# Reordering of the stage-0 pass: the adaLN partial sums and column production during the first half, and the evacuation of the Q/K projection accumulators before the last two head tiles

A Trainium2 kernel in Tile, reviewed for correctness before it was run.

## The reference

~~~python
import math
import jax, jax.numpy as jnp
from jax import lax
import numpy as np
D_MODEL = 1024
BATCH = 1
SEQ = 1024
DEPTH = 1
N_DIFF_HEADS = 4
DIFF_HEAD_DIM = 64
DIFF_WIDTH = N_DIFF_HEADS * 2 * DIFF_HEAD_DIM
N_MLA_HEADS = 4
MLA_NOPE_DIM = 128
MLA_ROPE_DIM = 64
MLA_QK_DIM = MLA_NOPE_DIM + MLA_ROPE_DIM
MLA_V_DIM = 128
MLA_Q_RANK = 384
MLA_KV_RANK = 256
MLA_WIDTH = N_MLA_HEADS * MLA_V_DIM
MIX_WIDTH = DIFF_WIDTH + MLA_WIDTH
IN_WIDTH = 3 * DIFF_WIDTH + MLA_Q_RANK + MLA_KV_RANK + MLA_ROPE_DIM
IN_SPLITS = [DIFF_WIDTH, 2 * DIFF_WIDTH, 3 * DIFF_WIDTH,
             3 * DIFF_WIDTH + MLA_Q_RANK, 3 * DIFF_WIDTH + MLA_Q_RANK + MLA_KV_RANK]
D_FF = -(-8 * D_MODEL // (3 * 256)) * 256
N_MOD = 6
Q_BLOCK = 128
ROPE_THETA = 10000.0
EPS = 1e-6
kernel_name = "hybrid_diffattn_mla_adaln_block"
def rms_norm(x, g):
    xf = x.astype(jnp.float32)
    y = xf * lax.rsqrt(jnp.mean(xf * xf, axis=-1, keepdims=True) + EPS)
    return (y * g.astype(jnp.float32)).astype(x.dtype)
def apply_rope(x, cos, sin):
    half = x.shape[-1] // 2
    x1, x2 = x[..., :half], x[..., half:]
    return jnp.concatenate([x1 * cos - x2 * sin, x1 * sin + x2 * cos], axis=-1)
def _scores(q, k, start, end, scale):
    s = jnp.einsum('bqhd,bkhd->bhqk', q[:, start:end], k[:, :end],
                   preferred_element_type=jnp.float32)
    return s * scale
def diff_attention(q1, q2, k1, k2, v, lam, slopes):
    S = q1.shape[1]
    scale = DIFF_HEAD_DIM ** -0.5
    outs = []
    for start in range(0, S, Q_BLOCK):
        end = start + Q_BLOCK
        rel = jnp.arange(start, end)[:, None] - jnp.arange(end)[None, :]
        causal = rel >= 0
        alibi = -slopes[:, None, None] * rel.astype(jnp.float32)[None]
        s1 = jnp.where(causal, _scores(q1, k1, start, end, scale) + alibi, -jnp.inf)
        s2 = jnp.where(causal, _scores(q2, k2, start, end, scale) + alibi, -jnp.inf)
        p = jax.nn.softmax(s1, axis=-1) - lam * jax.nn.softmax(s2, axis=-1)
        outs.append(jnp.einsum('bhqk,bkhd->bqhd', p.astype(v.dtype), v[:, :end]))
    return jnp.concatenate(outs, axis=1)
def causal_attention(q, k, v, scale):
    S = q.shape[1]
    outs = []
    for start in range(0, S, Q_BLOCK):
        end = start + Q_BLOCK
        causal = (jnp.arange(start, end)[:, None] - jnp.arange(end)[None, :]) >= 0
        s = jnp.where(causal, _scores(q, k, start, end, scale), -jnp.inf)
        p = jax.nn.softmax(s, axis=-1)
        outs.append(jnp.einsum('bhqk,bkhd->bqhd', p.astype(v.dtype), v[:, :end]))
    return jnp.concatenate(outs, axis=1)
def hybrid_mixer(h, w_in, lq1, lk1, lq2, lk2, g_diff_out, g_q_lat, w_q_up,
                 g_kv_lat, w_kv_up, w_out, cos, sin, lambda_init):
    B, S, _ = h.shape
    proj = h @ w_in
    dq, dk, dv, q_lat, kv_lat, k_rope = jnp.split(proj, IN_SPLITS, axis=-1)
    dq = dq.reshape(B, S, N_DIFF_HEADS, 2, DIFF_HEAD_DIM)
    dk = dk.reshape(B, S, N_DIFF_HEADS, 2, DIFF_HEAD_DIM)
    dv = dv.reshape(B, S, N_DIFF_HEADS, 2 * DIFF_HEAD_DIM)
    lam = (jnp.exp(jnp.sum(lq1.astype(jnp.float32) * lk1.astype(jnp.float32)))
           - jnp.exp(jnp.sum(lq2.astype(jnp.float32) * lk2.astype(jnp.float32)))
           + lambda_init)
    slopes = 2.0 ** (-8.0 * jnp.arange(1, N_DIFF_HEADS + 1, dtype=jnp.float32) / N_DIFF_HEADS)
    o_diff = diff_attention(dq[..., 0, :], dq[..., 1, :], dk[..., 0, :], dk[..., 1, :],
                            dv, lam, slopes)
    o_diff = rms_norm(o_diff, g_diff_out) * (1.0 - lambda_init)
    q = (rms_norm(q_lat, g_q_lat) @ w_q_up).reshape(B, S, N_MLA_HEADS, MLA_QK_DIM)
    q_nope, q_pe = q[..., :MLA_NOPE_DIM], q[..., MLA_NOPE_DIM:]
    q_pe = apply_rope(q_pe, cos[:, None, :], sin[:, None, :])
    kv = (rms_norm(kv_lat, g_kv_lat) @ w_kv_up).reshape(B, S, N_MLA_HEADS, MLA_NOPE_DIM + MLA_V_DIM)
    k_nope, v = kv[..., :MLA_NOPE_DIM], kv[..., MLA_NOPE_DIM:]
    k_pe = apply_rope(k_rope, cos, sin)
    k_pe = jnp.broadcast_to(k_pe[:, :, None, :], (B, S, N_MLA_HEADS, MLA_ROPE_DIM))
    q_full = jnp.concatenate([q_nope, q_pe], axis=-1)
    k_full = jnp.concatenate([k_nope, k_pe], axis=-1)
    o_mla = causal_attention(q_full, k_full, v, MLA_QK_DIM ** -0.5)
    merged = jnp.concatenate([o_diff.reshape(B, S, DIFF_WIDTH),
                              o_mla.reshape(B, S, MLA_WIDTH)], axis=-1)
    return merged @ w_out
def swiglu(h, w_gate, w_up, w_down):
    return (jax.nn.silu(h @ w_gate) * (h @ w_up)) @ w_down
def setup_inputs(seed: int = 0) -> dict:
    key = jax.random.key(seed)
    ks = jax.random.split(key, 24)
    f32 = jnp.float32
    def w(k, fan_in, fan_out, mult=1.0):
        return jax.random.normal(k, (DEPTH, fan_in, fan_out), f32) * (fan_in ** -0.5) * mult
    def gain(k, n):
        return 1.0 + 0.1 * jax.random.normal(k, (DEPTH, n), f32)
    gate_offset = jnp.repeat(jnp.array([0.0, 0.0, 1.0, 0.0, 0.0, 1.0], f32), D_MODEL)
    return {
        "x": jax.random.normal(ks[0], (BATCH, SEQ, D_MODEL), f32),
        "c": jax.random.normal(ks[1], (BATCH, D_MODEL), f32),
        "w_ada": w(ks[2], D_MODEL, N_MOD * D_MODEL, 0.1),
        "b_ada": 0.02 * jax.random.normal(ks[3], (DEPTH, N_MOD * D_MODEL), f32) + gate_offset[None],
        "g_mix": gain(ks[4], D_MODEL),
        "w_in": w(ks[5], D_MODEL, IN_WIDTH),
        "lambda_q1": 0.1 * jax.random.normal(ks[6], (DEPTH, DIFF_HEAD_DIM), f32),
        "lambda_k1": 0.1 * jax.random.normal(ks[7], (DEPTH, DIFF_HEAD_DIM), f32),
        "lambda_q2": 0.1 * jax.random.normal(ks[8], (DEPTH, DIFF_HEAD_DIM), f32),
        "lambda_k2": 0.1 * jax.random.normal(ks[9], (DEPTH, DIFF_HEAD_DIM), f32),
        "g_diff_out": gain(ks[10], 2 * DIFF_HEAD_DIM),
        "g_q_lat": gain(ks[11], MLA_Q_RANK),
        "w_q_up": w(ks[12], MLA_Q_RANK, N_MLA_HEADS * MLA_QK_DIM),
        "g_kv_lat": gain(ks[13], MLA_KV_RANK),
        "w_kv_up": w(ks[14], MLA_KV_RANK, N_MLA_HEADS * (MLA_NOPE_DIM + MLA_V_DIM)),
        "w_out": w(ks[15], MIX_WIDTH, D_MODEL),
        "g_ffn": gain(ks[16], D_MODEL),
        "w_ffn_gate": w(ks[17], D_MODEL, D_FF),
        "w_ffn_up": w(ks[18], D_MODEL, D_FF),
        "w_ffn_down": w(ks[19], D_FF, D_MODEL),
        "g_final": 1.0 + 0.1 * jax.random.normal(ks[20], (D_MODEL,), f32),
    }
def reference(x, c, w_ada, b_ada, g_mix, w_in, lambda_q1, lambda_k1, lambda_q2, lambda_k2,
              g_diff_out, g_q_lat, w_q_up, g_kv_lat, w_kv_up, w_out, g_ffn,
              w_ffn_gate, w_ffn_up, w_ffn_down, g_final):
    S = x.shape[1]
    inv_freq = ROPE_THETA ** (-jnp.arange(0, MLA_ROPE_DIM, 2, dtype=jnp.float32) / MLA_ROPE_DIM)
    ang = jnp.arange(S, dtype=jnp.float32)[:, None] * inv_freq[None, :]
    cos = jnp.cos(ang).astype(x.dtype)
    sin = jnp.sin(ang).astype(x.dtype)
    c_act = jax.nn.silu(c)
    for l in range(DEPTH):
        lambda_init = 0.8 - 0.6 * math.exp(-0.3 * l)
        mod = c_act @ w_ada[l] + b_ada[l]
        sh_a, sc_a, g_a, sh_f, sc_f, g_f = jnp.split(mod[:, None, :], N_MOD, axis=-1)
        h = rms_norm(x, g_mix[l]) * (1.0 + sc_a) + sh_a
        x = x + g_a * hybrid_mixer(h, w_in[l], lambda_q1[l], lambda_k1[l], lambda_q2[l],
                                   lambda_k2[l], g_diff_out[l], g_q_lat[l], w_q_up[l],
                                   g_kv_lat[l], w_kv_up[l], w_out[l], cos, sin, lambda_init)
        h = rms_norm(x, g_ffn[l]) * (1.0 + sc_f) + sh_f
        x = x + g_f * swiglu(h, w_ffn_gate[l], w_ffn_up[l], w_ffn_down[l])
    return rms_norm(x, g_final)
_drawn_inputs = setup_inputs
def setup_inputs(seed=0):
    import zlib
    import numpy as np
    out = dict(_drawn_inputs(seed))
    spreads = {}
    factors = {'lambda_q1': 200.0,
     'lambda_k2': 200.0,
     'g_q_lat': 6.939,
     'g_kv_lat': 4.117,
     'lambda_k1': 8.0}
    for name, (base, spread) in spreads.items():
        noise = np.random.default_rng([zlib.crc32(name.encode()), seed]).standard_normal(out[name].shape)
        drawn = base * np.exp(spread * noise) if base else spread * noise
        out[name] = __import__('jax').numpy.asarray(drawn.astype(out[name].dtype))
    for name, factor in factors.items():
        out[name] = (out[name] * factor).astype(out[name].dtype)
    return out
~~~

## The kernel before

This version passed the check below.

Parts that the change does not touch are left out, as marked.

~~~python
from contextlib import ExitStack
import numpy as np
import concourse.bass as bass
import concourse.tile as tile
from concourse import mybir
F32 = mybir.dt.float32
F32R = mybir.dt.float32r
AF = mybir.ActivationFunctionType
ALU = mybir.AluOpType
P = 128
S = 1024
D = 1024
KT = 8
NF = 22
EPS = 1e-6
SLOPES = [0.25, 0.0625, 0.015625, 0.00390625]
MLA_SCALE = 192 ** -0.5
NBUF = 49
LT = 4
PD = 1
DSP = 2
ALLOW = [(0, 'rope'), (12, ('qup', 2)), (25, None)]
SPILL = 'gpsimd'
DS = 4
ND = 2
LA = 5
PUMP = (1, 1)
LC = 1
KEEP = [(n, (0, b)) for n in ("qn", "kn", "qp") for b in range(2)]
LEAD = 2
COMB = lambda h, i: i < 5 or i%2
ND0 = 3
WOE = [('vector', 'gpsimd', None), ('vector', 'gpsimd', None), ('vector', 'gpsimd', None), ('vector', 'gpsimd', None), ('gpsimd', 'vector', None), ('gpsimd', 'vector', None), ('gpsimd', 'vector', None), ('gpsimd', 'vector', None)]
WOL = {-9: 0, -8: 1, -7: 2, -3: 3, 2: 5, 4: 7}
WOD = {1: [0], 3: [1], 5: [2]}
AL = {6: 0, 7: 2}
FILL0 = (1, 1, 1, 1)
LEAD2 = 4
GSP = 'gpsimd'
AHEAD = 4
DN = 4
LV = 2
NFILL = 20
GQ = 18
GK = 3
LA0 = 2
QRE = 'gpsimd'
ORD0 = [(1, 1), (0, 1), (0, 2), (1, 2), (0, 2), (0, 0), (0, 0), (0, 0), (1, 0), (1, 0), (1, 0), (1, 0)]
IT0 = (0, 4, 1, 2, 3, 5, 6, 7)
NLATE = 1
class Stream:
# ... lines 52 to 63 left out
    def load(self, n=1):
        for _ in range(n):
            if self.d < len(self.items):
                self.items[self.d][0]()
                self.d += 1
    def pump(self, n=1):
        for _ in range(n):
            if self.p >= self.end:
# ... lines 72 to 78 left out
    def need(self, name):
        self.end = max(self.end, self.index[name] + 1)
        while self.p <= self.index[name]:
            self.pump()
def emit(ctx, tc, a, out, dbg=None, rec=None):
    nc = rec or tc.nc
    con = ctx.enter_context(tc.tile_pool(name="con", bufs=1))
    sp = ctx.enter_context(tc.tile_pool(name="sp", bufs=1))
    sm = ctx.enter_context(tc.tile_pool(name="sm", bufs=1))
    pp = ctx.enter_context(tc.tile_pool(name="pp", bufs=1, space=bass.MemoryType.PSUM))
    dr = ctx.enter_context(tc.tile_pool(name="dr", bufs=1, space=bass.MemoryType.DRAM))
# ... lines 90 to 93 left out
    def slot(shape, dt, name):
# ... lines 95 to 97 left out
        return sp.tile([P] + list(shape), dt, name=n, tag="s", bufs=NBUF)
    def psd():
        return pp.tile([P, 2, 512], F32, name=nm("psd"), tag="d", bufs=ND)
    def psb():
        return pp.tile([P, 512], F32, name=nm("psb"), tag="b", bufs=8 - 2 * ND)
    def small(w, name, bufs=6):
        return sm.tile([P, w], F32, name=nm(name), tag=name, bufs=bufs)
# ... lines 105 to 111 left out
    def defer(n, fn):
        deferred.append([n, fn])
    def tick():
        for e in deferred:
            e[0] -= 1
# ... lines 117 to 120 left out
    def flush():
        while deferred:
            tick()
    pinned = [True]
    def pn(ins):
# ... lines 126 to 137 left out
    ident = con.tile([P, P], F32, name="ident")
    nc.scalar.dma_start(out=ident, in_=a["ident"])
    ones = con.tile([P, P], F32, name="ones")
    nc.vector.memset(ones, 1.0)
    mhalf = con.tile([P, 8], F32, name="mhalf")
    nc.vector.memset(mhalf, -0.5)
    warm = con.tile([P, 1], F32, name="warm")
    nc.scalar.activation(warm, ones[:, 0:1], AF.Silu)
    V = con.tile([P, 78], F32, name="V")
    V1 = con.tile([P, 48], F32, name="V1")
    cact = con.tile([P, 8], F32, name="cact")
    acol = con.tile([P, 2, 8], F32, name="acol")
    fcol = con.tile([P, 2, 8], F32, name="fcol")
    g08 = con.tile([P, 1], F32, name="g08")
    rsd = con.tile([P, 4, 8], F32, name="rsd")
    rs1 = con.tile([P, 4, 8], F32, name="rs1")
    neglam = con.tile([P, 1], F32, name="neglam")
# ... lines 155 to 173 left out
    W = {}
    CHUNKS = {0: 1, 1: 1, 2: 2, 4: 2, 6: 2}
# ... lines 176 to 183 left out
    def ada_kt(k, kt):
        n = CHUNKS[k]
        per = 4 // n
        return adar[k, kt // per][:, kt % per, :]
    def ada_sum(k, kts):
        w = 256 * CHUNKS[k]
        if 0 in kts:
            adac[k] = (psb(), slot([512], F32, "acc"))
        ps, acc = adac[k]
        for kt in kts:
            src = ada_kt(k, kt)
            c = cact[:, kt:kt + 1]
            if kt == 0:
                pn(nc.vector.tensor_scalar(out=ps[:, 0:w], in0=src, scalar1=c, scalar2=None, op0=ALU.mult))
            else:
                o = acc if kt == 7 else ps
                pn(nc.vector.scalar_tensor_tensor(out=o[:, 0:w], in0=src, scalar=c, in1=ps[:, 0:w], op0=ALU.mult, op1=ALU.add))
    def acol_of(k, n, sc, sh):
        ac = acol[:, 0, k:k + n]
        pn(nc.vector.tensor_tensor(out=ac, in0=sc, in1=V1[:, 8 + k:8 + k + n], op=ALU.add))
        pn(nc.vector.tensor_tensor(out=acol[:, 1, k:k + n], in0=sh, in1=V[:, 8 + k:8 + k + n], op=ALU.add))
        pn(nc.vector.tensor_tensor(out=ac, in0=ac, in1=V[:, 56 + k:56 + k + n], op=ALU.mult))
    def ada_cols(k):
        n = CHUNKS[k]
        ps, acc = adac.pop(k)
        for s in range(2 * n):
            pn(mm(ps[:, s:s + 1], lhsT=acc[:, s * 128:(s + 1) * 128], rhs=ones[:, 0:1], start=True, stop=True))
        sc = ps[:, 0:2 * n].rearrange("p (k s) -> p s k", s=2)
        return lambda: acol_of(k, n, sc[:, 0, :], sc[:, 1, :])
    raws = {}
    def witem(st, name, src, shape, eng=None, split_=None, view=None):
        def dma():
            raws[name] = slot(shape, F32, "raw")
            ld(out=raws[name], in_=src)
        def prep():
            hi = slot(shape, F32R, "whi")
            lo = slot(shape, F32R, "wlo")
            split(raws[name], hi, lo, eng)
            W[name] = (hi, lo)
            del raws[name]
        st.add(name, dma, prep)
    st = Stream(5)
    win = a["w_in"]
    raww = {}
    def load_w(k):
        raww[k] = slot([1024], F32, "raw")
        pn(ld(out=raww[k], in_=win[k * P:(k + 1) * P, 0:1024]))
    def whi(k, eng=None):
        W["s0", k] = (slot([1024], F32R, "whi"), slot([1024], F32R, "wlo"))
        if eng:
            pn(eng.tensor_copy(W["s0", k][0], raww[k]))
        else:
            pn(nc.scalar.copy(W["s0", k][0], raww[k]))
    def wlo(k):
        hi, lo = W["s0", k]
        sub(nc.gpsimd, lo, raww.pop(k), f(hi))
    load_x(0)
    load_x(1)
    load_ada(0, 0)
    load_x(2)
    load_x(3)
    load_ada(0, 1)
    load_ada(1, 0)
    load_w(0)
    load_ada(1, 1)
    load_w(1)
    for c in (2, 4, 6):
        for q in range(4):
            load_ada(c, q)
        load_w(c)
        load_w(c + 1)
    for t in range(4, 8):
        st.add(("x", t), lambda t=t: load_x(t), lambda t=t: x_norm(t))
    accs = {}
    def ada_items(sec, done):
        its = []
        for kt in range(8):
            def dma(kt=kt):
                raws[("ad", sec, kt)] = slot([1024], F32, "adr")
                ld(out=raws[("ad", sec, kt)], in_=a["w_ada"][kt * P:(kt + 1) * P, sec * 1024:(sec + 1) * 1024])
            def prep(kt=kt):
                src = raws.pop(("ad", sec, kt))
                c = cact[:, kt:kt + 1]
                if kt == 0:
                    accs[sec] = slot([1024], F32, "acc")
                    nc.vector.tensor_scalar(out=accs[sec], in0=src, scalar1=c, scalar2=None, op0=ALU.mult)
                else:
                    nc.vector.scalar_tensor_tensor(out=accs[sec], in0=src, scalar=c, in1=accs[sec],
                                                   op0=ALU.mult, op1=ALU.add)
                if kt == 7:
                    acc = accs.pop(sec)
                    defer(3, lambda: done(acc))
            its.append((("ad", sec, kt), dma, prep))
        return its
    gbc = {}
    def row_bc(sec):
        def dma():
            raws[("gb", sec)] = slot([1024], F32, "gbr")
            ld(out=raws[("gb", sec)], in_=a["b_ada"][0:1, sec * 1024:(sec + 1) * 1024].to_broadcast([P, 1024]))
        def done(acc):
            g = slot([1024], F32, "gbc")
            br = raws.pop(("gb", sec))
            for n in range(2):
                ps = psb()
                pin(mm(ps, lhsT=ones, rhs=acc[:, n * 512:(n + 1) * 512], start=True, stop=True))
                nc.vector.tensor_tensor(out=g[:, n * 512:(n + 1) * 512], in0=ps, in1=br[:, n * 512:(n + 1) * 512], op=ALU.add)
            gbc[sec] = g
        its = ada_items(sec, done)
        return its[:6] + [(("gb", sec), dma, lambda: None)] + its[6:]
    def col_sec(sec, fin):
        def done(acc):
            ps = psb()
            for j in range(8):
                pin(mm(ps[:, j:j + 1], lhsT=acc[:, j * 128:(j + 1) * 128], rhs=ones[:, 0:1], start=True, stop=True))
            fin(ps)
        return ada_items(sec, done)
    def fin_scf(ps):
        nc.vector.tensor_tensor(out=fcol[:, 0, :], in0=ps[:, 0:8], in1=V1[:, 32:40], op=ALU.add)
        nc.vector.tensor_tensor(out=fcol[:, 0, :], in0=fcol[:, 0, :], in1=V[:, 64:72], op=ALU.mult)
    def fin_shf(ps):
        nc.vector.tensor_tensor(out=fcol[:, 1, :], in0=ps[:, 0:8], in1=V[:, 32:40], op=ALU.add)
    def load_tabs():
        raws["rope"] = slot([8, 2, 64], F32, "rope")
        ld(out=raws["rope"], in_=a["rope"])
    for it in row_bc(2):
        st.add(*it)
    for q in range(4):
        witem(st, ("dv", q), win[q * 256:(q + 1) * 256, 1024:1536].rearrange("(k p) n -> p k n", p=P), [2, 512], nc.gpsimd)
    for it in col_sec(4, fin_scf):
        st.add(*it)
    for q in range(4):
        witem(st, ("lq", q), win[q * 256:(q + 1) * 256, 1536:1920].rearrange("(k p) n -> p k n", p=P), [2, 384])
    for q in range(3):
        n = 3 if q < 2 else 2
        witem(st, ("lk", q), win[q * 384:q * 384 + n * 128, 1920:2240].rearrange("(k p) n -> p k n", p=P), [n, 320])
    st.add("rope", load_tabs, lambda: None)
    for k in range(3):
        witem(st, ("qup", k), a["w_q_up"][k * P:(k + 1) * P, :], [768], nc.gpsimd)
    for k in range(2):
        witem(st, ("kvup", k), a["w_kv_up"][k * P:(k + 1) * P, :], [1024], nc.gpsimd)
    st3 = Stream(2)
    for it in col_sec(3, fin_shf):
        st3.add(*it)
    def x_norm(t):
        junk = slot([1024], F32, "junk")
        ss = small(1, "ss")
        pn(nc.scalar.activation(junk, xr[t], AF.Square, accum_out=ss))
        r = rstd_of(ss, D)
        pn(nc.vector.tensor_scalar(out=xr[t], in0=xr[t], scalar1=r, scalar2=None, op0=ALU.mult))
    hT = {}
    hps = {}
    def h_T(hf, k):
        ps = hps[hf, k] = psb()
        for t in range(4):
            pn(nc.tensor.transpose(ps[:, t * 128:(t + 1) * 128], xr[hf * 4 + t][:, k * 128:(k + 1) * 128], ident))
    def h_split(hf, k):
        ps = hps.pop((hf, k))
        if k % 2 == 0:
            hT[hf, k // 2] = (slot([2, 512], F32R, "hh"), slot([2, 512], F32R, "hl"))
        hi, lo = (z[:, k % 2, :] for z in hT[hf, k // 2])
        pn(nc.scalar.activation(ps, ps, AF.Identity, scale=acol[:, 0, k:k + 1], bias=acol[:, 1, k:k + 1]))
        split(ps, hi, lo)
    def h_op(hf, k):
        hi, lo = hT[hf, k // 2]
        return hi[:, k % 2, :], lo[:, k % 2, :]
    def mm3(o, A, B, start, stop):
        (ah, al), (bh, bl) = A, B
        mm(o, lhsT=ah, rhs=bh, start=start, stop=False)
        mm(o, lhsT=ah, rhs=bl, start=False, stop=False)
        mm(o, lhsT=al, rhs=bh, start=False, stop=stop)
    scr = {}
    def scratch(name, shape):
        scr[name] = dr.tile(shape, F32, name="scr_" + name)
    scratch("q", [4, 2, 2, P, 512])
    scratch("k", [4, 2, 2, P, 512])
    scratch("dv", [4, 2, P, 2, 4, 128])
    scratch("mv", [4, 2, P, 2, 4, 128])
    scratch("qn", [4, 2, P, 2, 512])
    scratch("kn", [4, 2, P, 2, 512])
    scratch("qp", [2, 2, P, 2, 512])
    def evac(ps, scale, hi, lo):
        if scale == 1.0:
            nc.scalar.copy(hi, ps)
            sub(nc.vector, lo, ps, f(hi))
        else:
            nc.scalar.activation(hi, ps, AF.Copy, scale=scale)
            nc.vector.scalar_tensor_tensor(out=lo, in0=ps, scalar=scale, in1=f(hi), op0=ALU.mult, op1=ALU.subtract)
    def evac_qk(ps, m, hf):
        E = slot([2, 512], F32R, "E")
        h = m % 4
        evac(ps, -0.125 / SLOPES[h] if m < 4 else 1.0, E[:, 0, :], E[:, 1, :])
        def spill():
            q = scr["q" if m < 4 else "k"][h, hf].rearrange("l p t -> p l t")
            nc.scalar.dma_start(out=q, in_=f(E))
        defer(DS, spill)
    def s0_pass(tgt, ms, hf, k, z):
        h = h_op(hf, k)
        w = W["s0", k]
        for m, o in zip(ms, tgt):
            pn(mm(o, lhsT=w[z == 2][:, m * 128:(m + 1) * 128], rhs=h[z == 1], start=(k == 0 and z == 0), stop=(k == 7 and z == 2)))
    def g1(hf, between, then):
        d = [psd() for _ in range(2)]
        tgt = [d[m // 2][:, m % 2, :] for m in range(4)] + [psb(), psb()]
        for k in range(8):
            for z in range(3):
                s0_pass(tgt, range(6), hf, k, z)
                between(k, z)
        last = []
        for m in range(6, 8):
            d2 = psb()
            last.append(d2)
            for k in range(8):
                for z in range(3):
                    s0_pass([d2], [m], hf, k, z)
            for e in ((4, 5, 0), (1, 2, 3))[m - 6]:
                evac_qk(tgt[e], e, hf)
                tick()
                st.pump(1)
            then(m)
        for m in range(6, 8):
            evac_qk(last[m - 6], m, hf)
            tick()
    for t in range(4):
        x_norm(t)
    ps0 = psd()
    def ada0(kts):
        for s in range(2):
            for kt in kts:
                pn(mm(ps0[:, s, 0:1], lhsT=ada_kt(0, kt)[:, s * 128:(s + 1) * 128], rhs=cact[:, kt:kt + 1], start=kt == 0, stop=kt == 7))
    ada0(range(4))
    h_T(0, 0)
    ada0(range(4, 8))
    ada_sum(1, range(2))
    acol_of(0, 1, ps0[:, 0, 0:1], ps0[:, 1, 0:1])
    whi(0, nc.gpsimd)
    wlo(0)
    ada_sum(1, range(2, 4))
    h_split(0, 0)
    ada_sum(1, range(4, 8))
    whi(1)
    wlo(1)
    def g1_0(k, z):
        if z == 0 and k < 7:
            if k in (3, 5):
                ada_cols(k + 1)()
            h_T(0, k + 1)
            if k in (3, 5):
                h_split(0, k + 1)
        if k == 0 and z == 1:
            ada_cols(1)()
            h_split(0, 1)
            ada_sum(2, range(8))
            whi(2)
            wlo(2)
            whi(3)
            wlo(3)
        if k == 1 and z == 2:
            ada_cols(2)()
            h_split(0, 2)
        if z == 1 and k in (2, 4, 6):
            h_split(0, k + 1)
        if k in (2, 4) and z == 1:
            ada_sum(k + 2, range(8))
            for j in (k + 2, k + 3):
                whi(j)
                wlo(j)
        if k == 6 and z == 1:
            st.ahead = 5
            st.allow(("ad", 2, 3))
            st.need(("x", 7))
    def g1_0t(m):
        if m == 6:
            h_T(1, 0)
            h_split(1, 0)
    def g1_1(k, z):
        if k < 7:
            if z == 0:
                h_T(1, k + 1)
                h_split(1, k + 1)
        if z == 2:
            st.pump(2)
    g1(0, g1_0, g1_0t)
    pinned[0] = False
    st.ahead = 4
    st.allow(("dv", 3))
    g1(1, g1_1, lambda m: None)
    st.need(("dv", 3))
    st.allow(("lk", 2))
    vt = {}
    def evac_v(ps, name, t):
        if t % 2 == 0:
            vt[name] = (slot([4, 2, 128], F32R, "vh"), slot([4, 2, 128], F32R, "vl"))
        hi, lo = vt[name]
        evac(ps.rearrange("p (h d) -> p h d", h=4), 1.0, hi[:, :, t % 2, :], lo[:, :, t % 2, :])
        if t % 2 == 0:
            return
        def spill():
            u = t - 1
            for l, z in ((0, hi), (1, lo)):
                nc.scalar.dma_start(out=scr[name][:, u // 4, :, l, u % 4:u % 4 + 2, :].rearrange("h p t d -> p h (t d)"),
                                    in_=f(z).rearrange("p h t d -> p h (t d)"))
        defer(DS, spill)
    ql = {}
    kvl = {}
    KB = {}
    lat = {}
    def lat_q(t):
        d = psb()
        for k in range(8):
            A = [z[:, (t % 4) * 128:(t % 4 + 1) * 128] for z in h_op(t // 4, k)]
            mm3(d[:, 0:384], A, [z[:, k % 2, :] for z in W["lq", k // 2]], k == 0, k == 7)
        n = slot([384], F32, "latq")
        ss = small(1, "ssq")
        nc.scalar.activation(n, d[:, 0:384], AF.Square, accum_out=ss)
        nc.scalar.activation(n, d[:, 0:384], AF.Copy, scale=rstd_of(ss, 384))
        lat["q", t] = n
    def lat_k(t):
        d = psb()
        for k in range(8):
            A = [z[:, (t % 4) * 128:(t % 4 + 1) * 128] for z in h_op(t // 4, k)]
            mm3(d[:, 0:320], A, [z[:, k % 3, :] for z in W["lk", k // 3]], k == 0, k == 7)
        n = slot([640], F32, "latk")
        ss = small(1, "ssk")
        nc.scalar.activation(n[:, 0:256], d[:, 0:256], AF.Square, accum_out=ss)
        rk = rstd_of(ss, 256)
        cs = raws["rope"][:, t, 0, :]
        sn = raws["rope"][:, t, 1, :]
        x = n[:, 512:576]
        nc.scalar.copy(x, d[:, 256:320])
        e = nc.gpsimd
        e.tensor_tensor(out=n[:, 384:448], in0=x, in1=cs, op=ALU.mult)
        e.tensor_tensor(out=n[:, 448:480], in0=x[:, 32:64], in1=sn[:, 0:32], op=ALU.mult)
        e.tensor_tensor(out=n[:, 480:512], in0=x[:, 0:32], in1=sn[:, 32:64], op=ALU.mult)
        for u in range(2):
            e.tensor_tensor(out=n[:, 256 + 64 * u:320 + 64 * u], in0=n[:, 384:448], in1=n[:, 448:512], op=ALU.add)
        nc.vector.tensor_scalar(out=n[:, 0:256], in0=d[:, 0:256], scalar1=rk, scalar2=None, op0=ALU.mult)
        lat["k", t] = n
    def lat_T(kind, hf):
        dst, n, col = (ql, 3, 72) if kind == "q" else (kvl, 2, 75)
        pair = None
        for c in range(3):
            ps = psb()
            for t in range(4):
                nc.tensor.transpose(ps[:, t * 128:(t + 1) * 128], lat[kind, hf * 4 + t][:, c * 128:(c + 1) * 128], ident)
            if c == 0:
                pair = (slot([2, 512], F32R, "lh"), slot([2, 512], F32R, "ll"))
            if c < 2:
                hi, lo = (z[:, c, :] for z in pair)
            else:
                t = slot([2, 512], F32R, "lx")
                hi, lo = t[:, 0, :], t[:, 1, :]
            if c < n:
                gcol = V[:, col + c:col + c + 1]
                nc.scalar.activation(hi, ps, AF.Copy, scale=gcol)
                nc.vector.scalar_tensor_tensor(out=lo, in0=ps, scalar=gcol, in1=f(hi), op0=ALU.mult, op1=ALU.subtract)
                dst[hf, c] = (hi, lo)
            else:
                evac(ps, 1.0, hi, lo)
                KB[hf] = t
    op = {}
    def evac_E(ps, scale, name, idx):
        E = slot([2, 512], F32R, "E")
        evac(ps, scale, E[:, 0, :], E[:, 1, :])
        if (name, idx) in KEEP:
            op[(name,) + idx] = E
        else:
            defer(DS, lambda: sd(out=scr[name][idx], in_=f(E)))
    def up_feat(hf, h, name):
        d = psb()
        if name == "qn":
            n, c0, src, key = 3, h * 192, ql, "qup"
        else:
            n, c0, src, key = 2, h * 256, kvl, "kvup"
        for k in range(n):
            mm3(d, [z[:, c0:c0 + 128] for z in W[key, k]], src[hf, k], k == 0, k == n - 1)
        evac_E(d, -1.0 if name == "qn" else 1.0, name, (h, hf))
        tick()
    qr = {}
    def up_qpe(hf):
        for tt in range(4):
            if tt % 2 == 0:
                d = psb()
            o = d[:, (tt % 2) * 256:(tt % 2) * 256 + 256]
            for k in range(3):
                A = [z[:, tt * 128:(tt + 1) * 128] for z in ql[hf, k]]
                B = [z.rearrange("p (h c) -> p h c", c=192)[:, :, 128:192] for z in W["qup", k]]
                mm3(o, A, B, k == 0, k == 2)
            t = hf * 4 + tt
            n = slot([2, 2, 4, 64], F32, "qrt")
            x = o.rearrange("p (h c) -> p h c", c=64)
            cs = raws["rope"][:, t, 0, :].unsqueeze(1).to_broadcast([P, 4, 64])
            sn = raws["rope"][:, t, 1, :]
            t1, t2 = n[:, 0, 0], n[:, 0, 1]
            nc.vector.tensor_tensor(out=t1, in0=x, in1=cs, op=ALU.mult)
            nc.vector.tensor_tensor(out=t2[:, :, 0:32], in0=x[:, :, 32:64],
                                    in1=sn[:, 0:32].unsqueeze(1).to_broadcast([P, 4, 32]), op=ALU.mult)
            nc.vector.tensor_tensor(out=t2[:, :, 32:64], in0=x[:, :, 0:32],
                                    in1=sn[:, 32:64].unsqueeze(1).to_broadcast([P, 4, 32]), op=ALU.mult)
            r = slot([4, 2, 64], F32, "qr")
            getattr(nc, QRE).tensor_tensor(out=r, in0=t1.unsqueeze(2).to_broadcast([P, 4, 2, 64]),
                                    in1=t2.unsqueeze(2).to_broadcast([P, 4, 2, 64]), op=ALU.add)
            qr[hf, tt] = r
    def up_qpe_T(hf):
        for hp in range(2):
            E = slot([2, 512], F32R, "qp")
            for b in range(2):
                d = psb()
                for tt in range(4):
                    nc.tensor.transpose(d[:, tt * 128:(tt + 1) * 128],
                                        qr[hf, tt][:, hp * 2 + b].rearrange("p u c -> p (u c)"), ident)
                nc.scalar.activation(E[:, b, :], d, AF.Copy, scale=-1.0)
                nc.vector.scalar_tensor_tensor(out=E[64:128, b, :], in0=d[64:128], scalar=-1.0, in1=f(E[64:128, b, :]),
                                               op0=ALU.mult, op1=ALU.subtract)
            if ("qp", (hp, hf)) in KEEP:
                op["qp", hp, hf] = E
            else:
                defer(DS, lambda hp=hp, E=E: sd(out=scr["qp"][hp, hf], in_=f(E)))
            tick()
    def up_v(hf, tt):
        d = psb()
        for k in range(2):
            A = [z[:, tt * 128:(tt + 1) * 128] for z in kvl[hf, k]]
            B = [z.rearrange("p (h c) -> p h c", c=256)[:, :, 128:256] for z in W["kvup", k]]
            mm3(d, A, B, k == 0, k == 1)
        evac_v(d, "mv", hf * 4 + tt)
        tick()
    tabs = con.tile([P, 2, 1024], F32, name="tabs")
    pin(ld(out=tabs, in_=a["tabs"]))
    lam = slot([256], F32, "lam")
    ld(out=lam, in_=a["lam"].to_broadcast([P, 256]))
    lsum = small(2, "lsum")
    lj = slot([64], F32, "lj")
    for u in range(2):
        nc.vector.tensor_tensor_reduce(out=lj, in0=lam[:, u * 128:u * 128 + 64], in1=lam[:, u * 128 + 64:u * 128 + 128],
                                       op0=ALU.mult, op1=ALU.add, scale=1.0, scalar=0.0, accum_out=lsum[:, u:u + 1])
    nc.scalar.activation(lsum, lsum, AF.Exp)
    nc.vector.tensor_tensor(out=neglam, in0=lsum[:, 0:1], in1=lsum[:, 1:2], op=ALU.subtract)
    nc.vector.tensor_scalar(out=neglam, in0=neglam, scalar1=-1.0, scalar2=-0.2, op0=ALU.mult, op1=ALU.add)
    st2 = Stream(2)
    def row_item(key, src, sec, eng=nc.gpsimd, leng=None, heng=None):
        def dma():
            raws[key] = slot([1024], F32, "raw")
            ld(out=raws[key], in_=src)
        def prep():
            r = raws.pop(key)
            hi = slot([1024], F32R, "dhi")
            lo = slot([1024], F32R, "dlo")
            eng.tensor_tensor(out=r, in0=r, in1=gbc[sec], op=ALU.mult)
            split(r, hi, lo, leng, heng)
            W[key] = (hi, lo)
        st2.add(key, dma, prep)
    def down_item(fi):
        row_item(("down", fi), a["w_down"][fi * P:(fi + 1) * P, :], 5)
    def g_item(fi):
        witem(st2, ("g", fi), scr["g"][fi], [1024])
    for k in range(8):
        row_item(("wo", k), a["w_out"][k * P:(k + 1) * P, :], 2, *(e and getattr(nc, e) for e in WOE[k]))
    def ops_items(kind, c):
        key = (kind, c)
# ... lines 643 to 678 left out
    NP = NF // 2
    KINDS = ("gate", "up")
# ... lines 681 to 702 left out
    def loads_of(kind, h, hf):
# ... lines 704 to 711 left out
        else:
            if h % 2 == 0 and ("qp", (h // 2, hf)) not in KEEP:
                r.append(lambda: load_t(("qp", h // 2, hf), scr["qp"][h // 2, hf]))
            for n in ("qn", "kn"):
# ... lines 716 to 719 left out
    MG = {}
    su = {}
    PT = {}
# ... lines 723 to 727 left out
    def score_parts(n, unit):
        kind, h, i = unit
        L = 128 * (i + 1)
# ... lines 731 to 871 left out
    for z, u in enumerate(ms):
        while len(ds) > 0 and (nds - len(ds)) * DSP <= z:
            units.append(ds.pop(0))
        units.append(u)
    units += ds
    NU = len(units)
    NS = NU + LT + 2
# ... lines 879 to 885 left out
    def step(n, LA):
        k = 0
        while loads and (loads[0][0] <= n or (k < 2 and loads[0][0] <= n + LA)):
            loads.pop(0)[1]()
            k += 1
        sc = score_parts(n, units[n]) if n < NU else []
        tp = t_parts(n - LT, units[n - LT]) if LT <= n < NU + LT else []
        for z in range(2):
            if z < len(tp):
                tp[z]()
            if z == 0 and 1 <= n < NU + 1:
                mid(n - 1, units[n - 1])
            if z < len(sc):
# ... lines 899 to 901 left out
        if LT + 1 <= n < NU + LT + 1:
# ... lines 903 to 905 left out
            su.pop(n - LT - 1)
        tick()
    x1 = {}
    xn = {}
    h2 = {}
    def heads(o, hds, n, t):
        hf, c0 = t // 4, (t % 4) * 128
        for z, hd in enumerate(hds):
            L_ = [MG[hd, hf][:, l, c0:c0 + 128] for l in range(2)]
# ... lines 915 to 925 left out
    for t in range(8):
        d = psb()
        for k in range(8):
            A = [z[:, (t % 4) * 128:(t % 4 + 1) * 128] for z in h_op(t // 4, k)]
            mm3(d, A, [z[:, k % 2, :] for z in W["dv", k // 2]], k == 0, k == 7)
            if k % 2:
                st.pump(PD)
        evac_v(d, "dv", t)
        tick()
    st.need(("lq", 3))
    fill = []
    for t in range(8):
# ... lines 938 to 940 left out
    for t in range(8):
        fill.append((3.2, lambda t=t: (st.need(("lk", 2)), st.need("rope"), lat_k(t))))
        if t == 0:
            fill.append((1.3, lambda: lat_T("q", 1)))
        if t == 4:
            fill.append((1.3, lambda: lat_T("k", 0)))
    for hf in range(2):
        fill.append((4.0, lambda hf=hf: (st.need(("qup", 2)), up_qpe(hf))))
        for h in range(4):
            fill.append((1.95, lambda hf=hf, h=h: up_feat(hf, h, "qn")))
# ... lines 951 to 954 left out
    for hf in range(2):
        for h in range(4):
            fill.append((1.3, lambda hf=hf, h=h: (st.need(("kvup", 1)), up_feat(hf, h, "kn"))))
        for tt in range(4):
            fill.append((1.3, lambda hf=hf, tt=tt: up_v(hf, tt)))
# ... lines 960 to 963 left out
    for z, (cost, fn) in enumerate(fill):
        fn()
        for q, name in ALLOW:
            if z == q:
                st.allow(name)
        st.pump(PUMP[0] if z < nq else PUMP[1])
        tick()
        at += cost
        goal = n0 + (GQ - n0) * at / tq if at < tq else GQ + GK * (at - tq) / tk
        while done < min(NFILL, int(goal)):
            step(done, LA0)
            done += 1
    while st.p < st.end:
        st.pump()
    W.clear()
    for n in range(done, NS):
        step(n, LA)
        if n > done:
            st3.allow()
            st3.pump()
        if n - NU in WOL:
            st2.need(("wo", WOL[n - NU]))
# ... lines 986 to 1002 left out
    A = {}
# ... lines 1004 to 1032 left out
    def ahead(name, lead=LEAD):
# ... lines 1034 to 1036 left out
        while st2.p <= z:
            st2.pump()
    fill = [lambda z=z, jp=jp: half0(z, jp) for z in range(2) for jp in range(2)]
    def more(n):
# ... lines 1041 to 1064 left out
    def gu(c, kind, res):
# ... lines 1066 to 1068 left out
        C = [slot([2, 512], F32, "cf") for _ in range(2)]
# ... lines 1070 to 1102 left out
    def down(fs, t, last):
        c0 = t * 128
        L_ = [[g[:, c0:c0 + 128] for g in W["g", fi]] for fi in fs]
# ... lines 1106 to 1147 left out
    for c in range(NP):
        res = {}
        gen = [gu(c, kind, res) for kind in KINDS]
        for w, m in order if c == 0 else [(0, 0)] * 6 + [(1, 0)] * 6:
            next(gen[w])
            more(m)
            tick()
    A.clear()
    gbc["fin"] = slot([1024], F32, "gfin")
# ... lines 1157 to 1167 left out
_INS = ["x", "vecs", "ident", "ada_a", "ada_b", "w_ada", "b_ada", "w_in", "rope", "w_q_up", "w_kv_up", "tabs", "lam", "w_out",
# ... lines 1169 to 1201 left out
def kernel(**inputs):
# ... lines 1203 to 1206 left out
    for n, v in layout(inputs).items():
        arrays[f"in_{n}_dram"] = v
        a[n] = nc.dram_tensor(f"in_{n}_dram", v.shape, mybir.dt.from_np(v.dtype), kind="ExternalInput").ap()
    out = nc.dram_tensor("out_0_dram", (S, D), F32, kind="ExternalOutput").ap()
# ... lines 1211 to 1215 left out
~~~

## The change

The change tightens the first projection stage. The partial sums of adaLN chunk 2 are cut into pieces and interleaved with chunk 1's column matmuls and `h_split(0, 1)`, so that the Vector engine has work while TensorE produces the columns, and chunk 2's columns are taken one pass earlier. In `g1`, the finished accumulators are evacuated before the matmuls of heads `m = 6, 7` are issued, so that their copies and spills overlap those matmuls.

~~~diff
--- before.py
+++ after.py
@@ -389,17 +389,17 @@
                 s0_pass(tgt, range(6), hf, k, z)
                 between(k, z)
         last = []
         for m in range(6, 8):
+            for e in ((4, 5, 0), (1, 2, 3))[m - 6]:
+                evac_qk(tgt[e], e, hf)
+                tick()
+                st.pump(1)
             d2 = psb()
             last.append(d2)
             for k in range(8):
                 for z in range(3):
                     s0_pass([d2], [m], hf, k, z)
-            for e in ((4, 5, 0), (1, 2, 3))[m - 6]:
-                evac_qk(tgt[e], e, hf)
-                tick()
-                st.pump(1)
             then(m)
         for m in range(6, 8):
             evac_qk(last[m - 6], m, hf)
             tick()
@@ -429,16 +429,18 @@
             h_T(0, k + 1)
             if k in (3, 5):
                 h_split(0, k + 1)
         if k == 0 and z == 1:
+            ada_sum(2, range(2))
             ada_cols(1)()
+            ada_sum(2, range(2, 4))
             h_split(0, 1)
-            ada_sum(2, range(8))
+            ada_sum(2, range(4, 8))
             whi(2)
             wlo(2)
             whi(3)
             wlo(3)
-        if k == 1 and z == 2:
+        if k == 1 and z == 1:
             ada_cols(2)()
             h_split(0, 2)
         if z == 1 and k in (2, 4, 6):
             h_split(0, k + 1)
~~~

## The check

The check is the build for the chip, then a run in the instruction-level simulator with its race detector on. The run must end, and the outputs must be finite and agree with the reference within bounds. The ways it can end:

A. it passes
B. a data race: two accesses to the same memory (SBUF, PSUM or DRAM) that nothing orders, a PSUM bank conflict among them
C. a semaphore race: a wait that different increments can meet, or an increment or clear that is not ordered with a wait and can change what the wait sees
D. deadlock or hang: instructions wait on each other for ever, whether the build finds the cycle, the simulator stops, or the run times out
E. NaN or inf turns up in an output or on the way
F. wrong values: finite, but they differ from the reference by more than the check allows
G. a read of memory that was never written or still holds another tile's data, or an access out of bounds
H. the build refuses the kernel: no space, an operand or instruction that the hardware rules do not allow, or a check of the builder such as low-precision accumulation
I. the chip stops the program with an error

## The review, before the run

**PSUM budget.** Tag "d" has `bufs=ND` = 2 tiles of two banks. Tag "b" has `bufs=8 - 2 * ND` = 4 tiles of one bank. The first part of the change adds demand on tag "b", so it is counted first.

First writes of tag "b" around the start of `g1(0, ...)`, in code order:

1. b1 is `hps[0,0]` from `h_T(0, 0)`. It is released by `h_split(0, 0)`, before `g1`.
2. b2 is the `ps` of `ada_sum(1, range(2))`. It stays live through `ada_cols(1)`, which writes its matmuls into `ps[:, s:s + 1]`, until `acol_of` has read `sc` and `sh` from it.
3. b3 and b4 are `tgt[4]` and `tgt[5]`, first written by `s0_pass(tgt, range(6), ...)` at k=0, z=0. They stay live until after k=7.
4. b5 is `hps[0,1]`, from `h_T(0, k + 1)` at k=0, z=0. It takes b1's slot and lives until `h_split(0, 1)`.

When `between(0, 1)` begins, b2, b3, b4 and b5 hold all four slots. The old code then ran `ada_cols(1)()` and `h_split(0, 1)`, which freed b2 and b5, and only then `ada_sum(2, range(8))`.

The new code starts with `ada_sum(2, range(2))`. Its `adac[k] = (psb(), ...)` is a fifth tile, b6, first written by the kt=0 `nc.vector.tensor_scalar`.

**Who can free a slot for b6.**
- b2 needs `acol_of(1, ...)`, which is Vector work issued later in the code.
- b5 needs `h_split(0, 1)`. Its activation reads `acol[:, 0, 1:2]` and `acol[:, 1, 1:2]`, which the same `acol_of` writes.
- b3 and b4 need the remaining passes. These need `h_op(0, 1)` and so `h_split(0, 1)` again.

Every release passes through `acol_of(1)` on Vector.

**Can `acol_of(1)` overtake the blocked write?** Without ordering, the scheduler could run it first and nothing would stick. But both are wrapped: `pn(nc.vector.tensor_scalar(out=ps[:, 0:w], ...))` and `pn(nc.vector.tensor_tensor(out=ac, ...))`. `pinned[0]` stays True until after `g1(0, ...)`. The body of `pn` is left out. Its use on loads, matmuls and Vector work alike suggests that it fixes program order per engine.

Under that reading, the kt=0 write waits for a slot that only a later pinned Vector instruction can free. This is a cycle that the build should find. It is the place that deserves the least trust.

**Chunk 2 columns at k=1, z=1.** `h_T(0, 2)` is issued at (1, 0), and `ada_sum(2, range(4, 8))` has been issued at (0, 1). The operands exist in code order, so the move is harmless in itself.

**Split of the sum.** `if 0 in kts` allocates once, and later pieces reuse `adac[k]`. kt=7 writes `acc` and the earlier steps write `ps`, so the arithmetic is unchanged. `adac` is keyed by chunk, so two live entries do not mix.

**`g1` evacuation.** `tgt[0..5]` are complete after k=7, z=2, where `stop=(k == 7 and z == 2)`. Evacuating them before `d2` reads finished groups. The sets (4,5,0) and (1,2,3) still cover each tile once.
- The order of `E` slots against `then(6)`'s `hh`/`hl` slots is unchanged, because `s0_pass` takes no "s" slot.
- The order of "b" tiles is still `d2`, `h_T(1, 0)`, `d2`.
- `tick` and `st.pump(1)` occur equally often. The stream is open only to `("ad", 2, 3)`, so no deferred `done` takes a bank.
- `evac_qk`'s engines read PSUM behind dependencies that Tile tracks.

**Races and semaphores.** All synchronisation is Tile's, and no manual semaphore or critical section changes. The Vector writes and TensorE matmuls on one `ps` are ordered by tile dependencies.

**Numerics, shapes, uninitialised reads.** There are no new operands and no changed dtypes. `ps[:, 0:w]` is written at kt=0 before it is read. The column matmuls use start and stop both True, so stale bits do not matter.

Chances: A 9%, B 1%, C 1%, D 85%, E 0.5%, F 1%, G 1%, H 1%, I 0.5%.

Forecast: D

## The result

The version deadlocked.

~~~text
DeadlockException: Deadlock detected!
Tile psb_58_254 (needed by I-256, InstTensorScalarPtr from kernel.py::197) is waiting for a slot of tag 'b' of pool 'pp' (bufs=4); all of that tag's slots are held by psb_45_207, psb_55_235, psb_56_236, psb_57_243.
If the tiles on a line above must be live at the same time, raise bufs= for their tag or give some of them another tag.
  line 1213, in kernel: with tile.TileContext(nc) as tc, ExitStack() as ctx:
~~~

## The repair

A later version passed the same check. Against the failing version:

~~~diff
--- before.py
+++ after.py
@@ -179,39 +179,42 @@
         n = CHUNKS[k]
         per = 4 // n
         src = a["ada_a"][k] if n == 1 else a["ada_b"][k // 2 - 1]
         adar[k, q] = slot([per, 256 * n], F32, "ada")
         pn(ld(out=adar[k, q], in_=src[:, q * per:(q + 1) * per, :]))
     def ada_kt(k, kt):
         n = CHUNKS[k]
         per = 4 // n
         return adar[k, kt // per][:, kt % per, :]
-    def ada_sum(k, kts):
+    def ada_sum(k, kts, sb=False):
         w = 256 * CHUNKS[k]
         if 0 in kts:
-            adac[k] = (psb(), slot([512], F32, "acc"))
-        ps, acc = adac[k]
+            adac[k] = [None, slot([512], F32, "acc"), None]
+        e = adac[k]
+        if not sb and e[0] is None:
+            e[0] = psb()
         for kt in kts:
             src = ada_kt(k, kt)
             c = cact[:, kt:kt + 1]
+            o = e[1] if sb or kt == 7 else e[0]
             if kt == 0:
-                pn(nc.vector.tensor_scalar(out=ps[:, 0:w], in0=src, scalar1=c, scalar2=None, op0=ALU.mult))
+                pn(nc.vector.tensor_scalar(out=o[:, 0:w], in0=src, scalar1=c, scalar2=None, op0=ALU.mult))
             else:
-                o = acc if kt == 7 else ps
-                pn(nc.vector.scalar_tensor_tensor(out=o[:, 0:w], in0=src, scalar=c, in1=ps[:, 0:w], op0=ALU.mult, op1=ALU.add))
+                pn(nc.vector.scalar_tensor_tensor(out=o[:, 0:w], in0=src, scalar=c, in1=e[2][:, 0:w], op0=ALU.mult, op1=ALU.add))
+            e[2] = o
     def acol_of(k, n, sc, sh):
         ac = acol[:, 0, k:k + n]
         pn(nc.vector.tensor_tensor(out=ac, in0=sc, in1=V1[:, 8 + k:8 + k + n], op=ALU.add))
         pn(nc.vector.tensor_tensor(out=acol[:, 1, k:k + n], in0=sh, in1=V[:, 8 + k:8 + k + n], op=ALU.add))
         pn(nc.vector.tensor_tensor(out=ac, in0=ac, in1=V[:, 56 + k:56 + k + n], op=ALU.mult))
     def ada_cols(k):
         n = CHUNKS[k]
-        ps, acc = adac.pop(k)
+        ps, acc, _ = adac.pop(k)
         for s in range(2 * n):
             pn(mm(ps[:, s:s + 1], lhsT=acc[:, s * 128:(s + 1) * 128], rhs=ones[:, 0:1], start=True, stop=True))
         sc = ps[:, 0:2 * n].rearrange("p (k s) -> p s k", s=2)
         return lambda: acol_of(k, n, sc[:, 0, :], sc[:, 1, :])
     raws = {}
     def witem(st, name, src, shape, eng=None, split_=None, view=None):
         def dma():
             raws[name] = slot(shape, F32, "raw")
             ld(out=raws[name], in_=src)
@@ -424,19 +427,19 @@
     wlo(1)
     def g1_0(k, z):
         if z == 0 and k < 7:
             if k in (3, 5):
                 ada_cols(k + 1)()
             h_T(0, k + 1)
             if k in (3, 5):
                 h_split(0, k + 1)
         if k == 0 and z == 1:
-            ada_sum(2, range(2))
+            ada_sum(2, range(2), True)
             ada_cols(1)()
             ada_sum(2, range(2, 4))
             h_split(0, 1)
             ada_sum(2, range(4, 8))
             whi(2)
             wlo(2)
             whi(3)
             wlo(3)
         if k == 1 and z == 1:
~~~

## Which parts matter

Each of these was run through the same check:

- only the part of the repair at lines 208 to 208 (from `ps, acc = adac.pop(k)`) of the failing version: was refused by the build ("ValueError: not enough values to unpack (expected 3, got 2) /   line 467, in emit: g1(0, g1_0, g1_0t) /   line 390, in g1: between(k, z)")
- the repair without its part at lines 208 to 208 (from `ps, acc = adac.pop(k)`) of the failing version: was refused by the build ("ValueError: too many values to unpack (expected 2) /   line 470, in emit: g1(0, g1_0, g1_0t) /   line 393, in g1: between(k, z)")
- the repair without its part at lines 433 to 433 (from `ada_sum(2, range(2))`) of the failing version: deadlocked, as before

## Why

**The fault.** The change puts `ada_sum(2, range(2))` ahead of `ada_cols(1)()` at k=0, z=1 of `g1_0`. The kt=0 step of that call is the first write of a new tag "b" tile, created by `adac[k] = (psb(), slot([512], F32, "acc"))`. The tag has `bufs=8 - 2 * ND` = 4, and all four slots are taken at that point.

**Code order, holders first.**
- `ada_sum(1, range(2))` creates chunk 1's `ps`. Its last reader is `acol_of(1, ...)`, reached through `ada_cols(1)()`.
- `g1` creates `tgt[4]` and `tgt[5]` with `[psb(), psb()]`. They live until the evacuation after k=7.
- `h_T(0, 1)`, issued from `between(0, 0)`, creates `hps[0, 1]`. `h_split(0, 1)` frees it.
- `ada_sum(2, range(2))` is the waiter, issued from `between(0, 1)`.
- `ada_cols(1)()` and `h_split(0, 1)` come after the waiter.

**The tool's names fit.** Suppose `slot`, `psd` and `psb` draw on one name counter (their naming code is left out). Then chunk 1's `ps` is 45 and its "acc" is 46. The next six numbers go to `whi(0)` (47, 48), `h_split(0, 0)` (49, 50) and `whi(1)` (51, 52). The two `psd` are 53 and 54, `tgt[4]` and `tgt[5]` are 55 and 56, `hps[0, 1]` is 57 and chunk 2's `ps` is 58. The message lists holders 45, 55, 56 and 57, with 58 waiting. It points at kernel.py::197, the kt=0 `tensor_scalar` of `ada_sum`.

**The cycle.**
- The waiter on Vector needs one of the four slots.
- The slot of chunk 1's `ps` needs `acol_of(1)`, which is Vector work later in the code.
- The slot of `hps[0, 1]` needs `h_split(0, 1)`, which reads the columns that `acol_of(1)` writes.
- `tgt[4]` and `tgt[5]` need the k=1 passes, and those need `h_split(0, 1)`.

So every release lies behind `acol_of(1)`, and `acol_of(1)` is held behind the waiter. Both are wrapped in `pn` while `pinned[0]` is True. The body of `pn` is left out. That it fixes the Vector order is inferred: without such an order the scheduler could have run `acol_of(1)` first.

**The repair.** `ada_sum(2, range(2), True)` writes kt=0 and kt=1 into the SBUF tile `e[1]`. `psb()` is called only in `ada_sum(2, range(2, 4))`, after `ada_cols(1)()` has freed chunk 1's bank. `e[2] = o` carries the running sum from SBUF into PSUM. This is a cure: the first piece no longer asks for a bank, and the peak stays at four. The Vector order that the change wanted is kept.

**What the runs decide.**
- Without the flag at line 433 the version "deadlocked, as before". The rewritten `ada_sum` alone does nothing, because by default it still calls `psb()` in the first piece.
- The edit at line 208 only matches the three-element entry. Alone, or left out, the build stops with an unpacking error.
- The flag cannot be passed without the new `ada_sum` signature. That combination was not run.

**What is unrelated.** The earlier evacuation in `g1` and the move of chunk 2's columns to k=1, z=1 both stand unchanged in the version that passed.

Putting `ada_sum(2, range(8))` back after `h_split(0, 1)`, with the rest of the change kept, should also remove the wait. That was not run.

## On a chip

The build stopped here, so no program reached a chip. If this order were emitted with real waits, it would hang: the Trainium skill's "TensorE: Matmul & The Clock Gate" says that the Vector queue is strict FIFO, so a kt=0 write waiting for a bank would keep back the `acol_of(1)` that frees it. That is reasoning from the code and that page; nothing shown ran it.

## The review in hindsight

The review was right about both the case and the place. The deciding step was to list the first writes of tag "b" in code order, reach "a fifth tile, b6" against four slots, and then ask what could free each holder. It found that "Every release passes through `acol_of(1)` on Vector". The four holders and the waiter in the tool's message fit b2, b3, b4, b5 and b6 one for one.

It then asked whether `acol_of(1)` could overtake the blocked write. It marked the answer as a reading of `pn`, whose body is left out, and the outcome fits that reading.

It also cleared the evacuation move in `g1` and the shift to k=1, z=1. Both remain in the version that passed. One of its reasons covers the first half only: `st.allow(("dv", 3))` precedes `g1(1, ...)`, so there the stream is no longer open only to `("ad", 2, 3)`, and the review did not show that no deferred `done` takes a bank in that half.

## What to carry to other kernels

When work is moved earlier to fill an engine's idle time, check whether its first instruction is also the first write of a new tile. Count the slots of that tag that are live at the new position, not at the old one. For each holder, name the instruction that frees it; if each of them depends on work later in the same engine's fixed order, the build will deadlock. Starting the early pieces in memory that is already free, and taking the scarce slot after the release, can keep the overlap.
